# A change to a kernel

A Trainium2 kernel in raw Bass. Each change is traced through the code before it is run; then its result is given, and at the end why.

## The inputs

From the reference program:

~~~python
D_MODEL = 1024
BATCH = 1
SEQ = 256
DEPTH = 2
CHUNK = 64
N_EVEN = (DEPTH + 1) // 2
N_ODD = DEPTH // 2
EPS = 1e-6
NEG_INF = -1e30
HEAD_DIM = 64
A_HEADS = 8
A_KV_HEADS = 2
A_GROUP = A_HEADS // A_KV_HEADS
A_WINDOW = 128
A_WIN_CHUNKS = A_WINDOW // CHUNK
B_HEADS = 8
B_LEFT_CHUNKS = 8
B_MAX_REL = 256
A_Q_W = A_HEADS * HEAD_DIM
A_KV_W = A_KV_HEADS * HEAD_DIM
B_W = B_HEADS * HEAD_DIM
IN_W = A_Q_W + 2 * A_KV_W + 3 * B_W
IN_SPLITS = [A_Q_W, A_Q_W + A_KV_W, A_Q_W + 2 * A_KV_W, A_Q_W + 2 * A_KV_W + B_W, A_Q_W + 2 * A_KV_W + 2 * B_W]
MIX_W = A_Q_W + B_W
C_HEADS = 16
C_Q_LORA = 384
C_KV_LORA = 256
C_NOPE = 64
C_ROPE = 32
C_QK = C_NOPE + C_ROPE
C_V = 64
ROPE_THETA = 10000.0
Q_BLOCK = 128
D_FF = 2816
N_EXPERTS = 8
TOP_K = 2
EXPERT_FF = 3584
kernel_name = "hybrid_chunk_causal_swa_u2_mla_moe"
~~~

The reference program's inputs, by name, type and shape:

~~~text
x: float32 [1, 256, 1024]
ev_attn_norm: float32 [1, 1024]
ev_w_in: float32 [1, 1024, 2304]
ev_a_q_norm: float32 [1, 64]
ev_a_k_norm: float32 [1, 64]
ev_a_sinks: float32 [1, 8]
ev_b_q_norm: float32 [1, 64]
ev_b_k_norm: float32 [1, 64]
ev_b_rel_bias: float32 [1, 8, 513]
ev_w_out: float32 [1, 1024, 1024]
ev_ffn_norm: float32 [1, 1024]
ev_w_gate: float32 [1, 1024, 2816]
ev_w_up: float32 [1, 1024, 2816]
ev_w_down: float32 [1, 2816, 1024]
od_attn_norm: float32 [1, 1024]
od_w_dq: float32 [1, 1024, 384]
od_q_a_norm: float32 [1, 384]
od_w_uq: float32 [1, 384, 1536]
od_w_dkv: float32 [1, 1024, 288]
od_kv_a_norm: float32 [1, 256]
od_w_ukv: float32 [1, 256, 2048]
od_q_norm: float32 [1, 96]
od_k_norm: float32 [1, 96]
od_w_o: float32 [1, 1024, 1024]
od_ffn_norm: float32 [1, 1024]
od_router: float32 [1, 1024, 8]
od_e_gate: float32 [1, 8, 1024, 3584]
od_e_up: float32 [1, 8, 1024, 3584]
od_e_down: float32 [1, 8, 3584, 1024]
~~~

## The kernel

This version passes the check below. Parts that the changes do not touch are left out, as marked.

~~~python
from contextlib import ExitStack
import numpy as np
import concourse.bass as bass
from concourse import mybir
ALU = mybir.AluOpType
ACT = mybir.ActivationFunctionType
AX = mybir.AxisListType
F32 = mybir.dt.float32
F32R = mybir.dt.float32r
I32 = mybir.dt.int32
U32 = mybir.dt.uint32
P = 128
D = 1024
KD = D // P
SEQ = 256
TB = SEQ // P
CHUNK = 64
EPS = 1e-6
NEG = -1e30
HD = 64
A_HEADS, A_KV, B_HEADS = 8, 2, 8
IN_W = 2304
MAX_REL = 256
C_HEADS, C_NOPE, C_ROPE, C_V = 16, 64, 32, 64
C_QK = C_NOPE + C_ROPE
Q_LORA, KV_LORA = 384, 256
D_FF = 2816
N_EXP = 8
E_FF = 3584
CAP = 128
OVER = 3
SLOTS = N_EXP + OVER
NW = 512
RING = 7
PIECE = KD * NW
SPLITS = 4
QUARTER = PIECE // 4
LEAD = SPLITS
E_PLACES = 7 * (0, 1, 2, 3, 4) + (0, 1, 2, 3) + 9 * (0, 1, 2, 3, 4)
AHEAD = 4
HEADS0 = A_HEADS + B_HEADS
HEADS = HEADS0 + C_HEADS
KBUFS = 4
LANES = 128 + 256
CHUNKS = (2, 2, 2, 1)
A_Q, A_K, A_V, B_Q, B_K, B_V = 0, 512, 640, 768, 1280, 1792
C_ID, C_TRI, C_IOTA, C_DIST, C_MASK, C_ROT = 0, 128, 256, 384, 768, 1152
C_TOK = C_ROT + TB * 2 * C_ROPE
C_ALL = C_TOK + TB
G_FWD = {0: 0, 1: KD, 2: 2 * KD, 3: 3 * KD}
G_QA = 4 * KD
G_KVA = G_QA + Q_LORA // P
G_AQ = G_KVA + KV_LORA // P
G_AK, G_BQ, G_BK, G_CQ, G_CK = (G_AQ + i for i in range(1, 6))
G_ALL = G_CK + 1
def gain_rows(inputs):
    g = np.ones((G_ALL, P), np.float32)
    for n, name in enumerate(("ev_attn_norm", "ev_ffn_norm", "od_attn_norm", "od_ffn_norm")):
        g[G_FWD[n]:G_FWD[n] + KD] = inputs[name].reshape(KD, P)
    g[G_QA:G_KVA] = inputs["od_q_a_norm"].reshape(-1, P)
    g[G_KVA:G_AQ] = inputs["od_kv_a_norm"].reshape(-1, P)
    for row, name in ((G_AQ, "ev_a_q_norm"), (G_AK, "ev_a_k_norm"), (G_BQ, "ev_b_q_norm"), (G_BK, "ev_b_k_norm")):
        g[row, 0:HD] = inputs[name][0]
    for row, name in ((G_CQ, "od_q_norm"), (G_CK, "od_k_norm")):
        g[row, 0:C_NOPE] = inputs[name][0, 0:C_NOPE]
    return g
# ... lines 67 to 86 left out
def plan(w):
    pieces, quarters = [], []
    def add(stage, src, nk, n, place, kind="", c=0):
        per = 2 if n <= NW else 1
        first = len(quarters)
        for k in range(0, nk, per):
            quarters.append((len(pieces), k, min(per, nk - k)))
        pieces.append(dict(stage=stage, src=src, nk=nk, n=n, place=place, kind=kind, c=c, per=per,
                           q0=first, q1=len(quarters)))
    def cols(ap, c0, n):
        return ap[0, :, c0:c0 + n].rearrange("(k p) n -> p k n", p=P)
# ... lines 98 to 103 left out
    down = lambda c: w["w_down"][0, chunks[c][0]:sum(chunks[c]), :].rearrange("(k p) n -> p k n", p=P)
    for c, (c0, n) in enumerate(chunks):
        for kind, name in (("gate", "w_gate"), ("up", "w_up")):
# ... lines 107 to 115 left out
    for j, (stage, src, nk, n) in enumerate(small):
# ... lines 117 to 120 left out
def expert_order():
    order = []
    last = len(CHUNKS) - 1
    for c, parts in enumerate(CHUNKS):
        order += [("gate", c, p) for p in range(parts)] + [("up", c, p) for p in range(parts)]
        for d in [c - 1] * (c > 0) + [c] * (c == last):
            order += [("down", d, p) for p in range(CHUNKS[d])]
    return order
def place_of(q):
    return E_PLACES[q % len(E_PLACES)]
def same_place_before(q):
    return max(r for r in range(q - len(E_PLACES), q) if place_of(r) == place_of(q))
def trunk(nc, a, out):
    x_in, const = a["x"], a["const"]
    weights = {"w_in": a["ev_w_in"], "w_out": a["ev_w_out"], "w_gate": a["ev_w_gate"], "w_up": a["ev_w_up"],
               "w_down": a["ev_w_down"], "w_dq": a["od_w_dq"], "w_uq": a["od_w_uq"], "w_dkv": a["od_w_dkv"],
               "w_ukv": a["od_w_ukv"], "w_o": a["od_w_o"]}
    pieces, quarters = plan(weights)
    NQ = len(quarters)
    order = expert_order()
    EQ = 4 * len(order)
    NCH = len(CHUNKS)
    uses = [0] * RING
    for p in pieces:
        p["turn"] = uses[p["place"]]
        uses[p["place"]] += 1
    stage_pieces = lambda s: [n for n, p in enumerate(pieces) if p["stage"] == s]
    with ExitStack() as ctx:
        def sb(name, shape, dt=F32):
            return ctx.enter_context(nc.sbuf_tensor(name, shape, dt))
        def sem(name):
            return ctx.enter_context(nc.semaphore(name))
        ring = sb("ring", [P, RING, PIECE])
        w_hi = sb("w_hi", [P, SPLITS, QUARTER], F32R)
        w_lo = sb("w_lo", [P, SPLITS, QUARTER], F32R)
        xres = sb("xres", [P, TB, D])
        h = sb("h", [P, TB, D])
# ... lines 158 to 161 left out
        gs = sb("gs", [P, TB, NW])
        act_t = sb("act_t", [P, TB, NW])
        y = sb("y", [P, D])
        cst = sb("cst", [P, C_ALL])
        ones = sb("ones", [P, P])
        g_rows = sb("g_rows", [G_ALL, P])
# ... lines 168 to 171 left out
        eps = sb("eps", [P, 1])
        ss = sb("ss", [P, 68])
        rt = sb("rt", [P, 68])
# ... lines 175 to 181 left out
        NORM = 66
# ... lines 183 to 195 left out
        bias0 = scratch[:, 4608:4608 + B_HEADS * P].rearrange("p (h n) -> p h n", h=B_HEADS)
        bias1 = scratch[:, 5632:5632 + 2 * B_HEADS * P].rearrange("p (h n) -> p h n", h=B_HEADS)
        lat = y[:, 0:TB * Q_LORA].rearrange("p (t n) -> p t n", t=TB)
        lkv = gsf[:, 0:TB * (KV_LORA + C_ROPE)].rearrange("p (t n) -> p t n", t=TB)
        bank = [ctx.enter_context(nc.psum_tensor(f"bank{i}", [P, NW], F32)) for i in range(8)]
        arrived = [sem(f"arrived{i}") for i in range(RING)]
        hi_ready = sem("hi_ready")
        lo_ready = sem("lo_ready")
        quarter_used = sem("quarter_used")
        x_loaded = [sem("x_loaded_0"), sem("x_loaded_1")]
        consts_loaded = sem("consts_loaded")
        tables_loaded = sem("tables_loaded")
        rows_loaded = sem("rows_loaded")
        gains_loaded = sem("gains_loaded")
        ones_set = sem("ones_set")
        gains_turned = sem("gains_turned")
        gain_cols_ready = sem("gain_cols_ready")
        act_step = sem("act_step")
        dve_step = sem("dve_step")
        norm_sqrt = sem("norm_sqrt")
        rinv_ready = sem("rinv_ready")
        h_ready = sem("h_ready")
        hT_turned = sem("hT_turned")
        hT_hi_ready = sem("hT_hi_ready")
        hT_lo_ready = sem("hT_lo_ready")
        copied_act = sem("copied_act")
        copied_dve = sem("copied_dve")
# ... lines 223 to 267 left out
        def sources(g):
# ... lines 269 to 273 left out
            if g < HEADS0:
                b = g - A_HEADS
                return (lambda t: proj[:, t, B_Q + b * HD:B_Q + (b + 1) * HD],
                        lambda t: proj[:, t, B_K + b * HD:B_K + (b + 1) * HD],
                        lambda t: proj[:, t, B_V + b * HD:B_V + (b + 1) * HD], HD)
            c = g - HEADS0
            return (lambda t: qc[:, t, c * C_QK:(c + 1) * C_QK],
                    lambda t: kbuf[:, g % KBUFS, t, :],
                    lambda t: kv[:, t, c * 128 + C_NOPE:(c + 1) * 128], C_QK)
        def o_place(dst, g):
            m = g % HEADS0
            r = 64 * (m % 2)
            return dst[r:r + 64, m // 2, :]
        def o_psum(g):
            r = 64 * (g % 2)
            return bank[6 + g % 2][r:r + 64, 0:SEQ]
        route = sb("route", [P, 16, TB * N_EXP])
        pos_t = sb("pos_t", [P, TB, SLOTS + 1])
        gate_t = sb("gate_t", [P, TB, SLOTS + 1])
        cnt = sb("cnt", [P, 4, N_EXP])
# ... lines 294 to 310 left out
        h_rows = nc.dram_tensor("h_rows", (SEQ, D), F32, kind="Internal").ap()
# ... lines 312 to 340 left out
        FACTOR = {"in": (NORM, rinv_ready, 1), "dq": (NORM, rinv_ready, 3), "dkv": (NORM, rinv_ready, 3),
                  "uq": (2, lat_rinv, 1), "ukv": (4, lat_rinv, 1)}
        X_ADDS = {0: 0, 1: 4, 2: 8, 3: 12}
        block = ctx.enter_context(nc.Block())
        @block.sync
        def _(sp):
            sp.dma_start(cst[:, 0:C_DIST], const[:, 0:C_DIST]).then_inc(consts_loaded, 16)
            for half in range(2):
                cols = slice(half * NW, (half + 1) * NW)
                sp.dma_start(xres[:, :, cols], x_in[0].rearrange("(t p) d -> p t d", p=P)[:, :, cols])\
                  .then_inc(x_loaded[half], 16)
            sp.dma_start(g_rows[:, :], a["gains"]).then_inc(gains_loaded, 16)
            for n, p in enumerate(pieces):
                before = [m for m in range(n) if pieces[m]["place"] == p["place"]]
                if before:
                    sp.wait_ge(lo_ready, pieces[before[-1]]["q1"])
                if p["stage"] == "ffn" and p["place"] >= 5 and all(pieces[m]["stage"] != "ffn" for m in before):
                    sp.wait_ge(pv_done, HEADS0)
                dst = ring[:, p["place"], 0:p["nk"] * p["n"]].rearrange("p (k n) -> p k n", k=p["nk"])
                sp.dma_start(dst, p["src"]).then_inc(arrived[p["place"]], 16)
                if n == 0:
                    sp.dma_start(cst[:, C_DIST:], const[:, C_DIST:]).then_inc(tables_loaded, 16)
            def load(e, i, kind, c, part):
                at = sum(CHUNKS[:c]) * NW
                rows = D // CHUNKS[c]
                if kind == "down":
                    src = a["od_e_down"][0, bass.ds(e, 1), at + part * NW:at + (part + 1) * NW, :].rearrange(
                        "o (k p) n -> p (o k) n", p=P)
                else:
                    src = a["od_e_" + kind][0, bass.ds(e, 1), part * rows:(part + 1) * rows,
                                            at:at + CHUNKS[c] * NW].rearrange("o (k p) n -> p (o k) n", p=P)
                dst = ring[:, i % RING, :].rearrange("p (k n) -> p k n", k=src.shape[1])
                sp.dma_start(dst, src).then_inc(arrived[i % RING], 16)
            for i, (kind, c, part) in enumerate(order):
                if i < RING:
                    before = [m for m in range(len(pieces)) if pieces[m]["place"] == i]
                    sp.wait_ge(lo_ready, pieces[before[-1]]["q1"])
                    if i == 5:
                        sp.wait_ge(pv_done, HEADS)
                else:
                    sp.wait_ge(lo_ready, NQ + 4 * (i - RING + 1))
                load(0, i, kind, c, part)
                if i == RING - 1:
                    sp.wait_ge(x_added, X_ADDS[3])
                    sp.dma_start(out[0].rearrange("(t p) d -> p t d", p=P), xres[:, :, :]).then_inc(x_stored, 16)
            with sp.Fori(1, N_EXP) as e:
                for i, (kind, c, part) in enumerate(order):
                    sp.wait_ge(lo_ready, e * EQ + (NQ + 4 * (i - RING + 1)))
                    load(e, i, kind, c, part)
            sp.wait_ge(route_ready, 1)
            over = sp.value_load(ids[0:1, 3:4], min_val=0, max_val=OVER)
            sp.wait_ge(spare_ready, 1)
            with sp.If(over > 0):
                with sp.Fori(0, over) as o:
                    e = sp.value_load(ids[0:1, bass.ds(o, 1)], min_val=0, max_val=N_EXP - 1)
                    for i, (kind, c, part) in enumerate(order):
                        sp.wait_ge(lo_ready, o * EQ + (N_EXP * EQ + NQ + 4 * (i - RING + 1)))
                        load(e, i, kind, c, part)
            slots = over + N_EXP
            for i in range((AHEAD + 3) // 4):
                sp.wait_ge(lo_ready, slots * EQ + (NQ + 4 * (i + 1 - RING)))
                load(0, i, *order[i])
            sp.wait_ge(x_stored, 16)
        def experts_pe(pe, three, turn_norm):
            turn_norm(3)
            pe.wait_ge(hT_lo_ready, 4 * KD)
            for k in range(KD):
                es = slice(k * N_EXP, (k + 1) * N_EXP)
                mm = three(bank[4][0:N_EXP, 0:SEQ], aT_hi[:, 0, es], aT_lo[:, 0, es], hT_hi[:, k, :], hT_lo[:, k, :],
                           k == 0, k == KD - 1)
            mm.then_inc(logits_done, 1)
            pe.wait_ge(logits_copied, 1)
            for t in range(TB):
                mm = pe.transpose(bank[4][:, SEQ + t * N_EXP:SEQ + (t + 1) * N_EXP],
# ... lines 415 to 427 left out
            def place():
                for t in range(TB):
                    mm = pe.matmul(bank[7][:, 0:2], oh[:, t, 0:CAP], pick_t[:, t, :], start=(t == 0), stop=(t == 1))
                mm.then_inc(placed, 1)
            def turn_rows():
                for k in range(KD):
                    mm = pe.transpose(bank[1 + k // 4 * 2][:, (k % 4) * P:(k % 4 + 1) * P],
                                      he[:, k * P:(k + 1) * P], ident)
                    if k % 4 == 3:
                        mm.then_inc(rows_turned, 1)
            def out(b):
                return bank[b][:, :].rearrange("p (a n) -> p a n", a=4)
# ... lines 440 to 460 left out
            with pe.Fori(0, slots) as s:
                def turn(c):
                    pe.wait_ge(e_hidden, s * NCH + (c + 1))
                    for part in range(CHUNKS[c]):
                        for b in range(4):
                            mm = pe.transpose(bank[6 + part][:, b * P:(b + 1) * P],
                                              y[:, part * NW + b * P:part * NW + (b + 1) * P], ident)
                    mm.then_inc(e_turned, 1)
                for i, (kind, c, part) in enumerate(order):
# ... lines 470 to 480 left out
                    if kind == "up" and c == 1 and whole:
                        pe.wait_ge(slot_ready, s + 2)
                        pe.wait_ge(e_aT_lo, s * NCH + 1)
                        place()
                    if kind == "up" and c == NCH - 1:
                        pe.wait_ge(gathered, s * 16 + 32)
                        turn_rows()
                    if kind == "gate" and c and whole:
                        if c == 2:
                            pe.wait_ge(idx_ready, s + 2)
                        turn(c - 1)
                pe.wait_ge(e_lo, s * 2 + 4)
        @block.tensor
        def _(pe):
            def three(dst, hi, lo, whi, wlo, first, final):
                pe.matmul(dst, hi, whi, start=first, stop=False)
                pe.matmul(dst, lo, whi, start=False, stop=False)
                return pe.matmul(dst, hi, wlo, start=False, stop=final)
            def product(q, dst, s_hi, s_lo):
                n, k0, kn = quarters[q]
                p = pieces[n]
                pe.wait_ge(lo_ready, q + 1)
                for k in range(k0, k0 + kn):
                    for t in range(TB):
                        for o in range(0, p["n"], NW):
                            m = min(NW, p["n"] - o)
                            at = (k - k0) * p["n"] + o
                            mm = three(dst(t, o // NW)[:, 0:m], s_hi(k, t), s_lo(k, t),
                                       w_hi[:, q % SPLITS, at:at + m], w_lo[:, q % SPLITS, at:at + m],
                                       *flags(p, k))
                mm.then_inc(quarter_used, 1)
                return mm
            def flags(p, k):
                if p["kind"] != "down":
                    return k == 0, k == p["nk"] - 1
                lastc = max(x["c"] for x in pieces if x["kind"] == "down")
                return k == 0 and p["c"] == 0, k == p["nk"] - 1 and p["c"] == lastc
            def sT(buf):
                return lambda k, t: buf[:, k, t * P:(t + 1) * P]
            def turn_norm(n):
                for b in range(4):
                    if n == 0:
                        pe.wait_ge(x_loaded[b // 2], 16)
                    else:
                        pe.wait_ge(x_added, X_ADDS[n] - 2 * TB + TB * (b // 2 + 1))
                    for kk in range(2):
                        for t in range(TB):
                            k = 2 * b + kk
                            at = kk * SEQ + t * P
                            mm = pe.transpose(bank[b][:, at:at + P], xres[:, t, k * P:(k + 1) * P], ident)
                    mm.then_inc(hT_turned, 1)
            def projection(stage, s_hi, s_lo):
                for i, c in stage_lin(stage):
                    if i >= 2:
                        prev = lin[i - 2]
                        pe.wait_ge(copied_act, prev["na"])
                        pe.wait_ge(copied_dve, prev["nd"])
                    p = pieces[c["piece"]]
                    for q in range(p["q0"], p["q1"]):
                        product(q, lambda t, half: bank[4 + 2 * (i % 2) + t], s_hi, s_lo)
            def attention(g0, g1):
                for i in range(g0, g1 + 5):
                    if i < g1:
                        qs, ks, _, w = sources(i)
                        if i == A_HEADS:
                            pe.wait_ge(normed_pool, 1)
                        if i >= HEADS0:
                            pe.wait_ge(k_ready, i - HEADS0 + 1)
                        for j, src in enumerate((qs(0), qs(1), ks(0), ks(1))):
                            mm = pe.transpose(bank[i % 2][0:w, j * P:(j + 1) * P], src, ident)
                        mm.then_inc(qk_turned, 1)
                    j = i - 1
                    if g0 <= j < g1:
                        w = sources(j)[3]
                        pe.wait_ge(qkT_ready, j + 1)
                        if j >= 2:
                            pe.wait_ge(max_ready, j - 1)
                        s = bank[2 + j % 2]
                        buf = qkT[0:w, j % 2, :]
                        pe.matmul(s[:, 0:P], buf[:, 0:P], buf[:, SEQ:SEQ + P], start=True, stop=True)
                        pe.matmul(s[:, P:LANES], buf[:, P:SEQ], buf[:, SEQ:2 * SEQ], start=True, stop=True)\
                          .then_inc(scored, 1)
                    j = i - 4
                    if g0 <= j < g1:
                        pe.wait_ge(p_ready, j + 1)
                        for m in range(3):
                            mm = pe.transpose(bank[4 + j % 2][:, m * P:(m + 1) * P],
                                              pn[:, j % 2, m * P:(m + 1) * P], ident)
                        mm.then_inc(p_turned, 1)
                    j = i - 5
                    if g0 <= j < g1:
                        vs = sources(j)[2]
                        pe.wait_ge(pT_ready, j + 1)
                        if j >= 2:
                            pe.wait_ge(o_lo, j - 1)
                        o = o_psum(j)
                        pe.matmul(o, vs(0), pT[:, j % 2, 0:SEQ], start=True, stop=False)
                        pe.matmul(o[:, P:SEQ], vs(1), pT[:, j % 2, SEQ:LANES], start=False, stop=True)\
                          .then_inc(pv_done, 1)
            def ffn():
                chunks = max(pieces[n]["c"] for n in stage_pieces("ffn")) + 1
                width = [min(NW, D_FF - c * NW) for c in range(chunks)]
                def turn(c):
                    pe.wait_ge(hidden_ready, c + 1)
                    for b in range(width[c] // P):
                        for t in range(TB):
                            at = (b % 2) * SEQ + t * P
                            mm = pe.transpose(bank[2 * (c % 2) + b // 2][:, at:at + P],
                                              act_t[:, t, b * P:(b + 1) * P], ident)
                    mm.then_inc(hidden_turned, 1)
                for n in stage_pieces("ffn"):
                    p = pieces[n]
                    c = p["c"]
                    if p["kind"] == "gate" and c >= 1:
                        pe.wait_ge(hidden_ready, c)
                    if p["kind"] == "up" and c >= 1:
                        pe.wait_ge(aT_lo_ready, c)
                    if p["kind"] == "down":
                        if c == chunks - 1:
                            turn(c)
                        pe.wait_ge(aT_lo_ready, c + 1)
                    base = {"gate": 2 * (c % 2), "up": 2 - 2 * (c % 2), "down": 4}[p["kind"]]
                    for q in range(p["q0"], p["q1"]):
                        if p["kind"] == "down":
                            product(q, lambda t, half: bank[4 + 2 * t + half], sT(aT_hi), sT(aT_lo))
                        else:
                            product(q, lambda t, half: bank[base + t], sT(hT_hi), sT(hT_lo))
                    if p["kind"] == "up" and c == 0 or p["kind"] == "down" and c < chunks - 2:
                        turn(c if p["kind"] == "up" else c + 1)
            pe.wait_ge(consts_loaded, 16)
            pe.wait_ge(gains_loaded, 16)
            pe.transpose(bank[7][:, 0:G_ALL], g_rows[:, :], ident[0:G_ALL, 0:G_ALL]).then_inc(gains_turned, 1)
            turn_norm(0)
            pe.wait_ge(hT_lo_ready, KD)
            projection("in", sT(hT_hi), sT(hT_lo))
            pe.wait_ge(queries_ready, 1)
            attention(0, HEADS0)
            pe.wait_ge(o_lo, HEADS0)
            projection("out", sT(hT_hi), sT(hT_lo))
            turn_norm(1)
            pe.wait_ge(hT_lo_ready, 2 * KD)
            ffn()
            turn_norm(2)
            pe.wait_ge(hT_lo_ready, 3 * KD)
            projection("dq", sT(hT_hi), sT(hT_lo))
            projection("dkv", sT(hT_hi), sT(hT_lo))
            pe.wait_ge(copied_act, lin[stage_lin("dkv")[-1][0]]["na"])
            pe.wait_ge(copied_dve, lin[stage_lin("dkv")[-1][0]]["nd"])
            for k in range(5):
                for t in range(TB):
                    src = lat[:, t, k * P:(k + 1) * P] if k < 3 else lkv[:, t, (k - 3) * P:(k - 2) * P]
                    mm = pe.transpose(bank[k // 2][:, (k % 2) * SEQ + t * P:(k % 2) * SEQ + (t + 1) * P],
                                      src, ident)
            mm.then_inc(lat_turned, 1)
            pe.wait_ge(lat_lo, 5)
# ... lines 636 to 644 left out
        def eights(ap):
            return ap.rearrange("p (a n) -> p a n", a=8)
        def experts_act(act, norm):
# ... lines 648 to 661 left out
            def take_gathered(first):
                for m in range(2):
                    act.wait_ge(rows_turned, first + m)
                    act.activation(hT_hi[:, 4 * m:4 * m + 4, 0:CAP],
                                   bank[1 + 2 * m][:, :].rearrange("p (a n) -> p a n", a=4), ACT.Copy)\
                       .then_inc(e_hi, 1)
# ... lines 668 to 670 left out
            for q in range(AHEAD):
                i, j = q // 4, q % 4
                if j == 0:
                    act.wait_ge(arrived[i], 16 * (uses[i] + 1))
                act.activation(e_hi_at[q], eights(ring[:, i, j * QUARTER:(j + 1) * QUARTER]), ACT.Copy)\
                   .then_inc(hi_ready, 1)
            with act.Fori(0, slots) as s:
                def split(q):
                    i, j = q // 4, q % 4
                    if j == 0:
                        turn = i // RING + 1
                        act.wait_ge(arrived[i % RING], s * (16 * len(order) // RING) + 16 * (uses[i % RING] + turn))
                    act.wait_ge(quarter_used, s * EQ + (NQ + same_place_before(q) + 1))
                    act.activation(e_hi_at[place_of(q)], eights(ring[:, i % RING, j * QUARTER:(j + 1) * QUARTER]),
                                   ACT.Copy).then_inc(hi_ready, 1)
                def turned(c):
                    act.wait_ge(e_turned, s * NCH + (c + 1))
                    for part in range(CHUNKS[c]):
                        o = act.activation(eT_hi[:, part * NW:(part + 1) * NW], bank[6 + part][:, :], ACT.Copy)
                    o.then_inc(e_aT_hi, 1)
# ... lines 691 to 718 left out
        def _(act):
            step = [0]
            def link(ins):
                step[0] += 1
                ins.then_inc(act_step, 1)
                act.wait_ge(act_step, step[0])
            split = [0]
            def split_to(q1):
                while split[0] < min(q1, NQ):
                    q = split[0]
                    n, k0, kn = quarters[q]
                    p = pieces[n]
                    if k0 == 0:
                        act.wait_ge(arrived[p["place"]], 16 * (p["turn"] + 1))
                    if q >= SPLITS:
                        act.wait_ge(quarter_used, q - SPLITS + 1)
                    m = kn * p["n"]
                    at = k0 * p["n"]
                    act.activation(w_hi[:, q % SPLITS, 0:m], ring[:, p["place"], at:at + m], ACT.Copy)\
                       .then_inc(hi_ready, 1)
                    split[0] += 1
            def load_rows():
                for dst, keys in ((bias0, P), (bias1, 2 * P)):
                    src = bass.AP(a["ev_b_rel_bias"].tensor, MAX_REL + 1 - P,
                                  [[1, P], [2 * MAX_REL + 1, B_HEADS], [1, keys]])
                    act.dma_start(dst, src).then_inc(braw_loaded, 16)
                act.dma_start(sinks[:, :], a["ev_a_sinks"].to_broadcast([P, A_HEADS])).then_inc(rows_loaded, 16)
                act.dma_start(gq[:, :], a["od_q_norm"].to_broadcast([P, C_QK])).then_inc(rows_loaded, 16)
                act.dma_start(gk[:, :], a["od_k_norm"].to_broadcast([P, C_QK])).then_inc(rows_loaded, 16)
            def norm(n):
                if n == 0:
                    act.wait_ge(gain_cols_ready, 1)
                for k in range(KD):
                    if k % 2 == 0:
                        act.wait_ge(hT_turned, 4 * n + k // 2 + 1)
                    act.activation(hT_hi[:, k, :], bank[k // 2][:, (k % 2) * SEQ:(k % 2 + 1) * SEQ], ACT.Copy,
                                   scale=g_cols[:, G_FWD[n] + k:G_FWD[n] + k + 1]).then_inc(hT_hi_ready, 1)
                if n == 0:
                    split_to(LEAD)
                    load_rows()
                    act.wait_ge(x_loaded[0], 16)
                    act.wait_ge(x_loaded[1], 16)
                    act.wait_ge(ones_set, 1)
                else:
                    act.wait_ge(x_added, X_ADDS[n])
                for t in range(TB):
                    sq = act.activation(h[:, t, :], xres[:, t, :], ACT.Square, accum_out=ss[:, NORM + t:NORM + t + 1])
                link(sq)
                act.activation(rt[:, NORM:NORM + TB], ss[:, NORM:NORM + TB], ACT.Sqrt, bias=eps[:, 0:1],
                               scale=1.0 / D).then_inc(norm_sqrt, 1)
            def projection(stage, then=None):
                for i, c in stage_lin(stage):
                    p = pieces[c["piece"]]
                    for q in range(p["q0"], p["q1"]):
                        split_to(q + LEAD)
                    if not c["add"]:
                        act.wait_ge(quarter_used, p["q1"])
                        scale = 1.0
                        if stage in FACTOR:
                            col, ready, n = FACTOR[stage]
                            act.wait_ge(ready, n)
                            scale = rinv[:, col:col + 1]
                        act.activation(dest[stage](0, c["j"], c["n"]), bank[4 + 2 * (i % 2)][:, 0:c["n"]],
                                       ACT.Copy, scale=scale).then_inc(copied_act, 1)
                    if then is not None:
                        then(c["j"], lin[i])
            def attention(g0, g1):
                act.wait_ge(rows_loaded, 48)
                for i in range(g0, g1 + 5):
                    if i < g1:
                        w = sources(i)[3]
                        q_col, k_col = ((G_AQ, G_AK) if i < A_HEADS else (G_BQ, G_BK) if i < HEADS0
                                        else (G_CQ, G_CK))
                        act.wait_ge(qk_turned, i + 1)
                        for at, col in ((0, q_col), (SEQ, k_col)):
                            o = act.activation(qkT[0:w, i % 2, at:at + SEQ], bank[i % 2][0:w, at:at + SEQ],
                                               ACT.Copy, scale=g_cols[0:w, col:col + 1])
                        o.then_inc(qkT_ready, 1)
                    j = i - 2
                    if g0 <= j < g1:
                        act.wait_ge(max_ready, j + 1)
                        b = j % 2
                        act.activation(sc[j % 3][:, 0:P], sc[j % 3][:, 0:P], ACT.Exp, bias=nmax[:, b, 0:1],
                                       accum_out=esum[:, b, 0:1])
                        e = act.activation(sc[j % 3][:, P:LANES], sc[j % 3][:, P:LANES], ACT.Exp, bias=nmax[:, b, 1:2],
                                           accum_out=esum[:, b, 1:2])
                        if j < A_HEADS:
                            e = act.activation(esum[:, b, 2:4], nmax[:, b, 0:2], ACT.Exp,
                                               bias=sinks[:, j:j + 1])
                        e.then_inc(exp_ready, 1)
                    j = i - 4
                    if g0 <= j < g1:
                        act.wait_ge(p_turned, j + 1)
                        act.activation(pT[:, j % 2, :], bank[4 + j % 2][:, 0:LANES], ACT.Copy)\
                           .then_inc(pT_ready, 1)
                    j = i - 5
                    if g0 <= j < g1:
                        act.wait_ge(pv_done, j + 1)
                        act.activation(o_place(hT_hi, j), o_psum(j), ACT.Copy).then_inc(o_hi, 1)
            def ffn():
                for n in stage_pieces("ffn"):
                    p = pieces[n]
                    c = p["c"]
                    if p["kind"] == "down" and p["q1"] == pieces[stage_pieces("ffn")[-1]]["q1"]:
                        turned(c)
                    for q in range(p["q0"], p["q1"]):
                        split_to(q + LEAD)
                    if p["kind"] == "gate":
                        act.wait_ge(quarter_used, p["q1"])
                        act.wait_ge(rinv_ready, 2)
                        for t in range(TB):
                            s = act.activation(gs[:, t, 0:p["n"]], bank[2 * (c % 2) + t][:, 0:p["n"]], ACT.Silu,
                                               scale=rinv[:, NORM + t:NORM + t + 1])
                        s.then_inc(silu_ready, 1)
                    if p["kind"] == "up" and c == 0 or p["kind"] == "down" and c < ffn_chunks - 2:
                        turned(c if p["kind"] == "up" else c + 1)
            ffn_chunks = (D_FF + NW - 1) // NW
            def turned(c):
                act.wait_ge(hidden_turned, c + 1)
                for m in range(min(NW, D_FF - c * NW) // (2 * P)):
                    o = act.activation(aT_hi[:, 2 * m:2 * m + 2, :].rearrange("p a n -> p (a n)"),
                                       bank[2 * (c % 2) + m][:, :], ACT.Copy)
                o.then_inc(aT_hi_ready, 1)
# ... lines 842 to 889 left out
            for dst, src in ((hf[:, 0:16 * C_QK], qc[:, 0, :]), (gsf[:, 0:10 * C_QK], qc[:, 1, 0:10 * C_QK]),
                             (y[:, 0:6 * C_QK], qc[:, 1, 10 * C_QK:])):
                act.activation(dst, src, ACT.Square).then_inc(squared, 1)
            def key_squares(j, chunk):
                act.wait_ge(copied_act, chunk["na"])
                act.wait_ge(copied_dve, chunk["nd"])
                if j == 0:
                    act.wait_ge(head_ss, 3)
                for t in range(TB):
                    nope = kv[:, t, j * NW:(j + 1) * NW].rearrange("p (h n) -> p h n", h=4)[:, :, 0:C_NOPE]
                    at = (2 * j + t) * 4 * C_NOPE
                    o = act.activation(hf[:, at:at + 4 * C_NOPE].rearrange("p (h n) -> p h n", h=4), nope,
                                       ACT.Square)
                o.then_inc(squared, 1)
# ... lines 904 to 924 left out
        def experts_dve(dve, norm, link):
            R = lambda i: route[:, i, :].rearrange("p (t e) -> p t e", e=N_EXP)
# ... lines 927 to 992 left out
            def take_placed():
                dve.tensor_copy(idx_next, bank[7][:, 0:1])
                dve.tensor_copy(gate_next, bank[7][:, 1:2]).then_inc(idx_ready, 1)
            dve.wait_ge(placed, 1)
            take_placed()
            def take_gathered(first):
                for m in range(2):
                    dve.wait_ge(e_hi, first + m)
                    dve.tensor_tensor(hT_lo[:, 4 * m:4 * m + 4, 0:CAP],
                                      bank[1 + 2 * m][:, :].rearrange("p (a n) -> p a n", a=4),
                                      hT_hi[:, 4 * m:4 * m + 4, 0:CAP].bitcast(F32), ALU.subtract).then_inc(e_lo, 1)
# ... lines 1004 to 1010 left out
                def split(q):
                    i, j = q // 4, q % 4
                    dve.wait_ge(hi_ready, s * EQ + (NQ + q + 1))
                    dve.tensor_tensor(e_lo_at[place_of(q)], eights(ring[:, i % RING, j * QUARTER:(j + 1) * QUARTER]),
                                      e_hi_at[place_of(q)].bitcast(F32), ALU.subtract).then_inc(lo_ready, 1)
                def turned(c):
                    dve.wait_ge(e_aT_hi, s * NCH + (c + 1))
                    for part in range(CHUNKS[c]):
                        at = slice(part * NW, (part + 1) * NW)
                        o = dve.tensor_tensor(eT_lo[:, at], bank[6 + part][:, :], eT_hi[:, at].bitcast(F32),
                                              ALU.subtract)
                    o.then_inc(e_aT_lo, 1)
# ... lines 1023 to 1053 left out
        def _(dve):
            step = [0]
            def mark(ins):
                step[0] += 1
                ins.then_inc(dve_step, 1)
                return step[0]
            def link(ins):
                step[0] += 1
                ins.then_inc(dve_step, 1)
                dve.wait_ge(dve_step, step[0])
            split = [0]
            def split_to(q1):
                while split[0] < min(q1, NQ):
                    q = split[0]
                    n, k0, kn = quarters[q]
                    p = pieces[n]
                    m = kn * p["n"]
                    at = k0 * p["n"]
                    dve.wait_ge(hi_ready, q + 1)
                    dve.tensor_tensor(w_lo[:, q % SPLITS, 0:m], ring[:, p["place"], at:at + m],
                                      w_hi[:, q % SPLITS, 0:m].bitcast(F32), ALU.subtract).then_inc(lo_ready, 1)
                    split[0] += 1
            def norm(n):
                if n == 0:
                    dve.wait_ge(gains_turned, 1)
                    link(dve.tensor_copy(g_cols[:, :], bank[7][:, 0:G_ALL]))
                    dve.tensor_scalar(g_cols[:, G_AQ:G_AQ + 1], g_cols[:, G_AQ:G_AQ + 1], HD ** -0.5, None, ALU.mult)
                    dve.tensor_scalar(g_cols[:, G_BQ:G_BQ + 1], g_cols[:, G_BQ:G_BQ + 1], HD ** -0.5, None, ALU.mult)\
                       .then_inc(gain_cols_ready, 1)
                    dve.wait_ge(gain_cols_ready, 1)
                for k in range(KD):
                    dve.wait_ge(hT_hi_ready, KD * n + 2 * (k // 2) + 2)
                    dve.scalar_tensor_tensor(hT_lo[:, k, :], bank[k // 2][:, (k % 2) * SEQ:(k % 2 + 1) * SEQ],
                                             g_cols[:, G_FWD[n] + k:G_FWD[n] + k + 1], hT_hi[:, k, :].bitcast(F32),
                                             ALU.mult, ALU.subtract).then_inc(hT_lo_ready, 1)
                if n == 0:
                    split_to(LEAD)
                dve.wait_ge(norm_sqrt, n + 1)
                dve.reciprocal(rinv[:, NORM:NORM + TB], rt[:, NORM:NORM + TB]).then_inc(rinv_ready, 1)
                dve.wait_ge(rinv_ready, n + 1)
            def projection(stage, then=None):
                for i, c in stage_lin(stage):
                    p = pieces[c["piece"]]
                    for q in range(p["q0"], p["q1"]):
                        split_to(q + LEAD)
                    dve.wait_ge(quarter_used, p["q1"])
                    if not c["add"]:
                        d, src = dest[stage](1, c["j"], c["n"]), bank[5 + 2 * (i % 2)][:, 0:c["n"]]
                        if stage in FACTOR:
                            col = FACTOR[stage][0] + 1
                            o = dve.tensor_scalar(d, src, rinv[:, col:col + 1], None, ALU.mult)
                        else:
                            o = dve.tensor_copy(d, src)
                        o.then_inc(copied_dve, 1)
                        if then is not None:
                            then(c["j"])
                    else:
                        for t in range(TB):
                            xs = xres[:, t, c["j"] * NW:(c["j"] + 1) * NW]
                            dve.tensor_tensor(xs, xs, bank[4 + 2 * (i % 2) + t][:, :], ALU.add).then_inc(x_added, 1)
            def attention(g0, g1):
                dve.wait_ge(rows_loaded, 48)
                dve.wait_ge(tables_loaded, 16)
                for i in range(g0, g1 + 5):
                    n, j = i - 3, i - 1
# ... lines 1119 to 1176 left out
            def turned(c):
                dve.wait_ge(aT_hi_ready, c + 1)
                for m in range(min(NW, D_FF - c * NW) // (2 * P)):
                    two = lambda b: b[:, 2 * m:2 * m + 2, :].rearrange("p a n -> p (a n)")
                    o = dve.tensor_tensor(two(aT_lo), bank[2 * (c % 2) + m][:, :], two(aT_hi).bitcast(F32),
                                          ALU.subtract)
                o.then_inc(aT_lo_ready, 1)
            def ffn():
                for n in stage_pieces("ffn"):
                    p = pieces[n]
                    c = p["c"]
                    if p["kind"] == "down" and n == stage_pieces("ffn")[-1]:
                        turned(c)
                    for q in range(p["q0"], p["q1"]):
                        split_to(q + LEAD)
                    if p["kind"] == "up":
                        dve.wait_ge(quarter_used, p["q1"])
                        dve.wait_ge(silu_ready, c + 1)
                        for t in range(TB):
                            o = dve.scalar_tensor_tensor(act_t[:, t, 0:p["n"]], bank[2 - 2 * (c % 2) + t][:, 0:p["n"]],
                                                         rinv[:, NORM + t:NORM + t + 1], gs[:, t, 0:p["n"]],
                                                         ALU.mult, ALU.mult)
                        o.then_inc(hidden_ready, 1)
                    if p["kind"] == "up" and c == 0 or p["kind"] == "down" and c < ffn_chunks - 2:
                        turned(c if p["kind"] == "up" else c + 1)
                dve.wait_ge(quarter_used, p["q1"])
                for half in range(2):
                    for t in range(TB):
                        xs = xres[:, t, half * NW:(half + 1) * NW]
                        dve.tensor_tensor(xs, xs, bank[4 + 2 * t + half][:, :], ALU.add).then_inc(x_added, 1)
            dve.memset(eps[:, :], EPS)
            dve.memset(ones[:, :], 1.0).then_inc(ones_set, 1)
            dve.wait_ge(x_loaded[0], 16)
            dve.wait_ge(x_loaded[1], 16)
            dve.wait_ge(consts_loaded, 16)
            norm(0)
            def in_sums(j):
# ... lines 1214 to 1235 left out
                if j == 4:
                    dve.wait_ge(head_sqrt, 2)
                    dve.reciprocal(rinv[:, 20:52], rt[:, 20:52]).then_inc(head_rinv, 1)
            projection("in", in_sums)
            attention(0, HEADS0)
# ... lines 1241 to 1252 left out
            dve.wait_ge(lat_ss, 1)
            dve.reciprocal(rinv[:, 2:6], rt[:, 2:6]).then_inc(lat_rinv, 1)
            dve.wait_ge(lat_rinv, 1)
            for t in range(TB):
                cos, sin = (cst[:, C_ROT + 64 * t + c:C_ROT + 64 * t + c + 16] for c in (0, C_ROPE))
                src = lkv[:, t, KV_LORA:]
                dve.wait_ge(gains_loaded, 16)
                link(dve.tensor_tensor(src, src, gk[:, C_NOPE:], ALU.mult))
                k1, k2 = src[:, 0:16], src[:, 16:32]
# ... lines 1262 to 1291 left out
            dve.wait_ge(head_sqrt, 3)
            dve.reciprocal(rinv[:, 32:64], rt[:, 32:64]).then_inc(head_rinv, 1)
            dve.reciprocal(rinv[:, 0:32], rt[:, 0:32]).then_inc(dve_rinv, 1)
            dve.wait_ge(dve_rinv, 1)
            link(dve.tensor_scalar(rinv[:, 0:32], rinv[:, 0:32], C_QK ** -0.5, None, ALU.mult))
# ... lines 1297 to 1300 left out
        def _(pool):
            pool.wait_ge(tables_loaded, 16)
            pool.wait_ge(braw_loaded, 32)
            for raw, c0, keys in ((bias0, C_MASK, P), (bias1, C_MASK + P, 2 * P)):
# ... lines 1305 to 1314 left out
            def link(ins):
                step[0] += 1
                ins.then_inc(pool_step, 1)
                pool.wait_ge(pool_step, step[0])
            def row_sum(dst, src, tmp):
                link(pool.tensor_tensor(tmp[:, :, 0:4], src[:, :, 0:4], src[:, :, 4:8], ALU.add))
                link(pool.tensor_tensor(tmp[:, :, 4:6], tmp[:, :, 0:2], tmp[:, :, 2:4], ALU.add))
                return pool.tensor_tensor(dst.unsqueeze(2), tmp[:, :, 4:5], tmp[:, :, 5:6], ALU.add)
            def make_k(c):
                if c >= KBUFS:
                    pool.wait_ge(qk_turned, HEADS0 + c - KBUFS + 1)
                b = (HEADS0 + c) % KBUFS
                for t in range(TB):
                    r = rinv[:, 32 + 16 * t + c:33 + 16 * t + c]
                    pool.tensor_scalar(kbuf[:, b, t, 0:C_NOPE], kv[:, t, c * 128:c * 128 + C_NOPE], r, None,
                                       ALU.mult)
                    o = pool.tensor_scalar(kbuf[:, b, t, C_NOPE:], kr[:, t, :], r, None, ALU.mult)
                o.then_inc(k_ready, 1)
# ... lines 1333 to 1343 left out
            def gather():
                pool.indirect_dma_start(he, None, h_rows, bass.IndirectOffsetOnAxis(ap=idx_next, axis=0))\
                    .then_inc(gathered, 16)
# ... lines 1347 to 1351 left out
            R = lambda i: route[:, i, :].rearrange("p (t e) -> p t e", e=N_EXP)
# ... lines 1353 to 1384 left out
_INS = ["x", "ev_w_in", "ev_a_sinks", "ev_b_rel_bias", "ev_w_out", "ev_w_gate", "ev_w_up", "ev_w_down", "od_w_dq",
        "od_w_uq", "od_w_dkv", "od_w_ukv", "od_q_norm", "od_k_norm", "od_w_o", "od_ffn_norm", "od_router",
        "od_e_gate", "od_e_up", "od_e_down"]
def kernel(**inputs):
# ... lines 1389 to 1395 left out
    for name, v in given.items():
        arrays[f"in_{name}_dram"] = v
        args[name] = nc.dram_tensor(f"in_{name}_dram", v.shape, mybir.dt.from_np(v.dtype), kind="ExternalInput").ap()
    out = nc.dram_tensor("out_0_dram", (1, SEQ, D), F32, kind="ExternalOutput").ap()
# ... lines 1400 to 1403 left out
~~~

## The check

Each version is built for the chip and then run in the instruction-level simulator with its race detector on. The run must end, and the outputs must be finite and agree with the reference within bounds. A version can fail by a data race, a semaphore race, a deadlock, NaN or inf, wrong values, a read of memory that it has not written, or a refusal by the build. The simulator fills memory that was never written with NaN and refuses most reads of bytes that still belong to an earlier tile. The race detector takes semaphore waits and drains, with what follows from them, as order. Queue order serves between TensorE's matmuls and transposes, except in the row-tile case below; on another engine it does not order a compute instruction's write after an earlier compute instruction's read, whatever the distance. It also counts as data races, when nothing orders them, two engines on one PSUM bank and 32-partition quadrant, reads included; two matmuls from different row tiles of one tiling mode into one bank and quadrant; and two Pool instructions in which different Q7 cores both read or both write the same 16 partitions, the cores being counted from each operand's start partition. A wait on an engine's compute instruction covers its earlier compute instructions. Most reads of SBUF or PSUM bytes last written under another tensor's name are refused, padding included.

## Change 1, to the kernel above

~~~diff
--- before.py
+++ after.py
@@ -141,6 +141,7 @@
     EQ = 4 * len(order)
     NCH = len(CHUNKS)
     uses = [0] * RING
+    uses[0] = -1
     for p in pieces:
         p["turn"] = uses[p["place"]]
         uses[p["place"]] += 1
@@ -199,6 +200,7 @@
         lkv = gsf[:, 0:TB * (KV_LORA + C_ROPE)].rearrange("p (t n) -> p t n", t=TB)
         bank = [ctx.enter_context(nc.psum_tensor(f"bank{i}", [P, NW], F32)) for i in range(8)]
         arrived = [sem(f"arrived{i}") for i in range(RING)]
+        first_arrived = [sem(f"first_arrived{j}") for j in range(4)]
         hi_ready = sem("hi_ready")
         lo_ready = sem("lo_ready")
         quarter_used = sem("quarter_used")
@@ -208,6 +210,7 @@
         rows_loaded = sem("rows_loaded")
         gains_loaded = sem("gains_loaded")
         ones_set = sem("ones_set")
+        eps_set = sem("eps_set")
         gains_turned = sem("gains_turned")
         gain_cols_ready = sem("gain_cols_ready")
         act_step = sem("act_step")
@@ -349,8 +352,13 @@
                 cols = slice(half * NW, (half + 1) * NW)
                 sp.dma_start(xres[:, :, cols], x_in[0].rearrange("(t p) d -> p t d", p=P)[:, :, cols])\
                   .then_inc(x_loaded[half], 16)
-            sp.dma_start(g_rows[:, :], a["gains"]).then_inc(gains_loaded, 16)
+                for j in (2 * half, 2 * half + 1):
+                    sp.dma_start(ring[:, 0, j * QUARTER:(j + 1) * QUARTER].rearrange("p (k n) -> p k n", k=2),
+                                 pieces[0]["src"][:, 2 * j:2 * j + 2, :]).then_inc(first_arrived[j], 16)
             for n, p in enumerate(pieces):
+                if n == 0:
+                    sp.dma_start(cst[:, C_DIST:], const[:, C_DIST:]).then_inc(tables_loaded, 16)
+                    continue
                 before = [m for m in range(n) if pieces[m]["place"] == p["place"]]
                 if before:
                     sp.wait_ge(lo_ready, pieces[before[-1]]["q1"])
@@ -358,8 +366,6 @@
                     sp.wait_ge(pv_done, HEADS0)
                 dst = ring[:, p["place"], 0:p["nk"] * p["n"]].rearrange("p (k n) -> p k n", k=p["nk"])
                 sp.dma_start(dst, p["src"]).then_inc(arrived[p["place"]], 16)
-                if n == 0:
-                    sp.dma_start(cst[:, C_DIST:], const[:, C_DIST:]).then_inc(tables_loaded, 16)
             def load(e, i, kind, c, part):
                 at = sum(CHUNKS[:c]) * NW
                 rows = D // CHUNKS[c]
@@ -403,8 +409,8 @@
             sp.wait_ge(x_stored, 16)
         def experts_pe(pe, three, turn_norm):
             turn_norm(3)
-            pe.wait_ge(hT_lo_ready, 4 * KD)
             for k in range(KD):
+                pe.wait_ge(hT_lo_ready, 3 * KD + k + 1)
                 es = slice(k * N_EXP, (k + 1) * N_EXP)
                 mm = three(bank[4][0:N_EXP, 0:SEQ], aT_hi[:, 0, es], aT_lo[:, 0, es], hT_hi[:, k, :], hT_lo[:, k, :],
                            k == 0, k == KD - 1)
@@ -492,6 +498,7 @@
                 pe.wait_ge(e_lo, s * 2 + 4)
         @block.tensor
         def _(pe):
+            normed = {stage_pieces(s)[0]: n for n, s in enumerate(("in", "ffn", "dq"))}
             def three(dst, hi, lo, whi, wlo, first, final):
                 pe.matmul(dst, hi, whi, start=first, stop=False)
                 pe.matmul(dst, lo, whi, start=False, stop=False)
@@ -500,6 +507,8 @@
                 n, k0, kn = quarters[q]
                 p = pieces[n]
                 pe.wait_ge(lo_ready, q + 1)
+                if n in normed:
+                    pe.wait_ge(hT_lo_ready, KD * normed[n] + k0 + kn)
                 for k in range(k0, k0 + kn):
                     for t in range(TB):
                         for o in range(0, p["n"], NW):
@@ -611,17 +620,14 @@
             pe.wait_ge(gains_loaded, 16)
             pe.transpose(bank[7][:, 0:G_ALL], g_rows[:, :], ident[0:G_ALL, 0:G_ALL]).then_inc(gains_turned, 1)
             turn_norm(0)
-            pe.wait_ge(hT_lo_ready, KD)
             projection("in", sT(hT_hi), sT(hT_lo))
             pe.wait_ge(queries_ready, 1)
             attention(0, HEADS0)
             pe.wait_ge(o_lo, HEADS0)
             projection("out", sT(hT_hi), sT(hT_lo))
             turn_norm(1)
-            pe.wait_ge(hT_lo_ready, 2 * KD)
             ffn()
             turn_norm(2)
-            pe.wait_ge(hT_lo_ready, 3 * KD)
             projection("dq", sT(hT_hi), sT(hT_lo))
             projection("dkv", sT(hT_hi), sT(hT_lo))
             pe.wait_ge(copied_act, lin[stage_lin("dkv")[-1][0]]["na"])
@@ -728,7 +734,9 @@
                     q = split[0]
                     n, k0, kn = quarters[q]
                     p = pieces[n]
-                    if k0 == 0:
+                    if n == 0:
+                        act.wait_ge(first_arrived[q], 16)
+                    elif k0 == 0:
                         act.wait_ge(arrived[p["place"]], 16 * (p["turn"] + 1))
                     if q >= SPLITS:
                         act.wait_ge(quarter_used, q - SPLITS + 1)
@@ -747,14 +755,19 @@
                 act.dma_start(gk[:, :], a["od_k_norm"].to_broadcast([P, C_QK])).then_inc(rows_loaded, 16)
             def norm(n):
                 if n == 0:
+                    act.dma_start(g_rows[:, :], a["gains"]).then_inc(gains_loaded, 16)
+                    act.wait_ge(eps_set, 1)
+                    act.activation(rt[:, 0:1], eps[:, 0:1], ACT.Sqrt)
+                    split_to(1)
                     act.wait_ge(gain_cols_ready, 1)
                 for k in range(KD):
+                    if n == 0 and k % 2 == 0 and k:
+                        split_to(k // 2 + 1)
                     if k % 2 == 0:
                         act.wait_ge(hT_turned, 4 * n + k // 2 + 1)
                     act.activation(hT_hi[:, k, :], bank[k // 2][:, (k % 2) * SEQ:(k % 2 + 1) * SEQ], ACT.Copy,
                                    scale=g_cols[:, G_FWD[n] + k:G_FWD[n] + k + 1]).then_inc(hT_hi_ready, 1)
                 if n == 0:
-                    split_to(LEAD)
                     load_rows()
                     act.wait_ge(x_loaded[0], 16)
                     act.wait_ge(x_loaded[1], 16)
@@ -1081,13 +1094,14 @@
                     dve.tensor_scalar(g_cols[:, G_BQ:G_BQ + 1], g_cols[:, G_BQ:G_BQ + 1], HD ** -0.5, None, ALU.mult)\
                        .then_inc(gain_cols_ready, 1)
                     dve.wait_ge(gain_cols_ready, 1)
+                    split_to(1)
                 for k in range(KD):
+                    if n == 0 and k % 2 == 0 and k:
+                        split_to(k // 2 + 1)
                     dve.wait_ge(hT_hi_ready, KD * n + 2 * (k // 2) + 2)
                     dve.scalar_tensor_tensor(hT_lo[:, k, :], bank[k // 2][:, (k % 2) * SEQ:(k % 2 + 1) * SEQ],
                                              g_cols[:, G_FWD[n] + k:G_FWD[n] + k + 1], hT_hi[:, k, :].bitcast(F32),
                                              ALU.mult, ALU.subtract).then_inc(hT_lo_ready, 1)
-                if n == 0:
-                    split_to(LEAD)
                 dve.wait_ge(norm_sqrt, n + 1)
                 dve.reciprocal(rinv[:, NORM:NORM + TB], rt[:, NORM:NORM + TB]).then_inc(rinv_ready, 1)
                 dve.wait_ge(rinv_ready, n + 1)
@@ -1204,7 +1218,7 @@
                     for t in range(TB):
                         xs = xres[:, t, half * NW:(half + 1) * NW]
                         dve.tensor_tensor(xs, xs, bank[4 + 2 * t + half][:, :], ALU.add).then_inc(x_added, 1)
-            dve.memset(eps[:, :], EPS)
+            dve.memset(eps[:, :], EPS).then_inc(eps_set, 1)
             dve.memset(ones[:, :], 1.0).then_inc(ones_set, 1)
             dve.wait_ge(x_loaded[0], 16)
             dve.wait_ge(x_loaded[1], 16)
~~~

### Trace

1. Hunks in order.
 - `uses[0] = -1`: shifts the `turn` of pieces in ring place 0.
 - New semaphores `first_arrived[0..3]` and `eps_set`.
 - SP: piece 0 is loaded as four DMAs into `ring[:, 0, ...]`, one semaphore each. The `g_rows` load leaves SP, and the tables load moves ahead of piece 1.
 - `experts_pe`: the router waits on `hT_lo_ready` per `k` (bank 4).
 - `product`: a new per-quarter wait for the first piece of `in`, `ffn` and `dq`. The three full waits KD, 2*KD and 3*KD are removed.
 - ACT `split_to`: waits on `first_arrived[q]` for piece 0. ACT `norm(0)` gains the `g_rows` DMA, a Sqrt into `rt[:, 0:1]`, and interleaved splits.
 - DVE `norm(0)`: interleaved splits. The `eps` memset increments `eps_set`.

2. Turn counts in place 0. Piece 0 gets turn -1, which nothing reads, because `if n == 0: act.wait_ge(first_arrived[q], 16)` takes that branch. The second piece in place 0 gets turn 0 and waits for `arrived[0]` at 16, which is its own DMA's increment. At the end `uses[0]` equals the number of increments actually posted, so `16 * (uses[i] + 1)` and `16 * (uses[i % RING] + turn)` in the experts count correctly. That piece 0 sits in place 0 with n = 512 is decided in left-out lines of plan. QUARTER = 1024 = 2 * 512 agrees with `k=2`.

3. Can the four DMAs mix their counts? Each has its own semaphore with one increment of 16. Reuse of place 0 waits for `lo_ready` at `pieces[before[-1]]["q1"]`, which is 4 after piece 0. DVE's fourth split follows ACT's through `hi_ready`, so both readers are finished. Nothing remains here.

4. Start-up order, checked for a cycle. ACT issues `g_rows`, waits for `eps_set` (DVE's first instruction), runs the Sqrt, then `split_to(1)` on `first_arrived[0]`. None of these needs ACT's later work. PE has `gains_loaded` from ACT's DMA, turns the gains into bank 7, and DVE copies them and raises `gain_cols_ready`. DVE `split_to(1)` needs `hi_ready` 1, given by ACT before it waits for the gain columns. At k=2, 4, 6 both engines split q=1, 2, 3, so four quarters are split, equal to LEAD. ACT's needs there are DMA arrivals and `hT_turned`, both independent of DVE's splits. No cycle forms.

5. The dummy Sqrt: `eps` is written by the memset and ordered by `eps_set`. Does its write of `rt[:, 0:1]` collide with later writers? `link(sq)` in `norm(0)` waits on a later ACT instruction, which covers the Sqrt, and later ACT work on `rt` follows it. DVE's reads follow ACT's increments such as `norm_sqrt`. One SBUF column in and one out is legal for ACT.

6. `in` with the new wait. For q=0, `KD * 0 + 0 + 2` = 2, so `hT_lo[:, 0:2]` is written, and `hT_hi` too since DVE waited for `hT_hi_ready` 2. For q=3 the value is 8. Destinations are `bank[4 + 2 * (i % 2) + t]`, thus banks 4 and 5, then 6 and 7. The norm reads banks 0 to 3. Bank 7's gains were copied before any `hT_lo_ready` increment. Disjoint, and closed.

7. `ffn` with the new wait. Which banks does its first piece write? The printed loop in `plan` takes gate first in chunk 0, and `base = {"gate": 2 * (c % 2), ...}` gives 0 at c=0. So `product(q, lambda t, half: bank[base + t], ...)` writes bank 0 for t=0 and bank 1 for t=1.
 `turn_norm(1)` has just put the transposed residual in banks 0 to 3: b=0 holds k=0,1; b=1 holds k=2,3; b=2 holds k=4,5; b=3 holds k=6,7. Both norms read `bank[k // 2]`, so bank 1 is read at k=2 and k=3 by ACT (Copy to `hT_hi`) and by DVE (`scalar_tensor_tensor` to `hT_lo`).

8. Is bank 1 protected by another wait? The first quarter waits for `hT_lo_ready` at 8 * 1 + 0 + 2 = 10, reached after DVE's k=0 and k=1. Those depend on `hT_hi_ready` 8 + 2 = 10, ACT's k=0 and 1 only. DVE's k=2 waits for `hT_hi_ready` 12 and then reads bank 1, after the increment PE used.
 Could `lo_ready` delay PE past the norm? In `projection("out")` both engines run `split_to(q + LEAD)`. With the last out quarter at Q-1, the splits reach quarters below Q + 3, so ffn quarters Q, Q+1 and Q+2 are split before `norm(1)`. `lo_ready` at Q + 1 is therefore already available, and orders nothing about bank 1. The gate branch has `c >= 1` on its `hidden_ready` wait, so it is skipped at c=0.

9. Result of that ordering: PE's t=1 matmul with `start=True` on bank 1, columns 0 to 511, is unordered with ACT's and DVE's reads of k=2 and k=3. It touches the same bytes in every quadrant. The removed `pe.wait_ge(hT_lo_ready, 2 * KD)` was the wait that covered it. The PSUM page of the Trainium skill also says that two engines on one bank and quadrant at the same time collide, reads included. If the matmul lands early, the transposed activations for k=2 and 3 are lost as well, giving wrong numbers. The missing order exists on every schedule.

10. Remaining places. `dq` goes through `projection`, whose banks are 4 to 7, apart from the norm's 0 to 3; its first piece waits for 16 + k0 + kn, and the last quarter reaches 24. The router waits for 24 + k + 1 and writes bank 4, also apart. ACT and DVE do not touch bank 4 in the norm itself. The rest of experts_pe, experts_act and experts_dve is partly left out and not judged.

11. Weighing. The start-up changes and the counts hold. The fault is in the first gate piece of `ffn`, whose destination bank 1 still holds operands that the norm is reading. Wrong values are a possible consequence, but the absent order is certain and is met first. The forecast is a data race on PSUM bank 1 between TensorE and ACT or DVE.

Verdict before the run: it fails with a data race (chance of passing: 3 in 100).

### Result

The version failed with a data race.

~~~text
PsumBankConflict: PSUM bank conflict (core 0): PE WRITE(bank1) and the earlier Activation READ(bank1) both use PSUM bank 1, partitions 0-31, and nothing orders them: the earlier instruction is Activation instruction #168 and engine PE is only synchronized with Activation instructions through #166.
Prior Instruction I-4038 : ACT Activation out=[dt.float32r@hT_hi_set+768:[[2048, 128], [1, 256]]] in=[dt.float32@bank1_set+256:[[512, 128], [1, 256]], 0, dt.float32@g_cols_set+11:[[43, 128], [1, 1]], 0] func=ActivationFunctionType.Copy  update:S[hT_hi_ready]++1
Current Instruction I-1181 :  PE Matmult out=[dt.float32@bank1_set:[[512, 128], [1, 512]]] in=[dt.float32r@w_hi_set:[[4096, 128], [1, 512]], dt.float32r@hT_hi_set+128:[[2048, 128], [1, 128]]] start_tensor_calc=True stop_tensor_calc=False tile_size=(128, 128) tile_position=(0, 0) 
~~~

## Trying a fix

Steps 7 to 9 found this. Activation #168 reads `bank1_set+256` with `g_cols_set+11`, hence `norm(1)` at k=3; PE's first `ffn` gate write to bank 1 is ordered only through #166. The repair must restore the wait for 2*KD before `ffn()` writes banks 0 and 1.

~~~diff
--- before.py
+++ after.py
@@ -627,4 +627,5 @@
             projection("out", sT(hT_hi), sT(hT_lo))
             turn_norm(1)
+            pe.wait_ge(hT_lo_ready, 2 * KD)
             ffn()
             turn_norm(2)
~~~

At `hT_lo_ready` 16 DVE has finished reading banks 0 to 3, and its own waits on `hT_hi_ready` cover ACT's reads, so both gate banks are free. PE issues `turn_norm(1)` first, so no cycle forms. `in` and `dq` keep their waits per quarter in banks 4 to 7. The remaining risk is the router: its operands in `aT_hi` and `aT_lo` are likely prepared before `norm(3)`, but those lines are left out. Chance of passing: 88 in 100.

The patched version passed the check.

The run confirms that the restored wait closes the race; a chip did not run it. It adds more order than needed: it takes back the early start of the `ffn` gate and leaves the wait per quarter idle there. "The repair must restore the wait for 2*KD" is false: at 12 both engines have left banks 0 and 1, and the waits per quarter reach 16 before `up` writes banks 2 and 3 (a wait for 12 was not run). The try's "likely" on router operands guessed at left-out lines; the pass raised nothing there.

## Why change 1 failed

The rule that decides is in the check's description and in the PSUM page of the Trainium skill: two engines on one bank and quadrant need an order, reads included. Before the change the wait for 2*KD gave it, since DVE's eighth `hT_lo` of `norm(1)` follows every bank read of that norm by ACT and DVE. A chip is open to harm too (not run): an early matmul overwrites columns not yet read, or collides.

The trace in hindsight. The forecast was right, by the real cause. Steps 7 and 8 decided it, and step 9 names the removed wait. One remark in step 1 is false: the tables load does not move ahead of piece 1, because it was already issued between pieces 0 and 1. Nothing in the forecast rests on it. The message confirms the pair with ACT; DVE's reads of bank 1 at k=2 and k=3 are unordered by the same count, though the message does not name them. Step 2 rested piece 0's place and width on left-out lines of `plan`, and step 10 left the unprinted expert parts open. The patched version's pass settles both for the checker.

To carry over. When one full wait is split into per-piece waits on operands, check also what the full wait protected at the destination: for each matmul that a new threshold lets start earlier, compare its PSUM banks with those that other engines have yet to read at that threshold.
